# A change to a kernel

A Trainium2 kernel in Tile. Each change is traced through the code before it is run; then its result is given, and at the end why.

## The inputs

From the reference program:

~~~python
D_MODEL = 1024
BATCH = 1
SEQ = 256
DEPTH = 2
GRID_W = 64
CTX_LEN = 256
EPS = 1e-6
HA = 4
DKA = 128
DVA = 128
CONV_K = 3
CHUNK_A = 64
HB = 4
DKB = 64
DVB = 128
GATE_RANK = 16
GATE_NORM = 16.0
CHUNK_B = 16
HC = 4
DKC = 64
DVC = 128
Q_BLOCK = 128
ROPE_THETA = 10000.0
D_FF = 2816
N_EXPERTS = 8
TOP_K = 2
N_DENSE = (DEPTH + 1) // 2
N_MOE = DEPTH // 2
CONV_CH = 2 * HA * DKA + HA * DVA
IN_SIZES = (HA * DKA, HA * DKA, HA * DVA, HA * DVA, 2 * HA, 2 * HA,
            HB * DKB, HB * DKB, HB * DVB, HB * DVB, 2 * GATE_RANK,
            2 * HC * DKC, 2 * HC * DKC, HC * DVC,
            3 * D_MODEL)
IN_COLS = sum(IN_SIZES)
kernel_name = 'hybrid_deltanet_gla_diffattn_moe_dit'
_drawn_inputs = setup_inputs
def setup_inputs(seed: int = 0) -> dict:
    key = jax.random.key(seed)
    ks = iter(jax.random.split(key, 40))
    f32 = jnp.float32
    def nrm(shape, scale):
        return jax.random.normal(next(ks), shape, f32) * scale
    def gain(shape):
        return 1.0 + nrm(shape, 0.02)
    dt = jnp.exp(jax.random.uniform(next(ks), (DEPTH, 2, HA), f32, math.log(1e-3), math.log(1e-1)))
    return {
        'x': nrm((BATCH, SEQ, D_MODEL), 1.0),
        'c': nrm((BATCH, D_MODEL), 1.0),
        'ctx': nrm((BATCH, CTX_LEN, D_MODEL), 1.0),
        'c_ctx': nrm((D_MODEL,), 1.0),
        'w_mod': nrm((DEPTH, D_MODEL, 6 * D_MODEL), 0.5 * D_MODEL ** -0.5),
        'b_mod': nrm((DEPTH, 6 * D_MODEL), 0.01),
        'norm1_g': gain((DEPTH, D_MODEL)),
        'norm2_g': gain((DEPTH, D_MODEL)),
        'w_in': nrm((DEPTH, D_MODEL, IN_COLS), D_MODEL ** -0.5),
        'conv_a': nrm((DEPTH, CONV_K, CONV_CH), CONV_K ** -0.5),
        'a_log': jnp.log(jax.random.uniform(next(ks), (DEPTH, 2, HA), f32, 1.0, 16.0)),
        'dt_bias': dt + jnp.log(-jnp.expm1(-dt)),
        'gn_a': gain((DEPTH, DVA)),
        'w_gate2': nrm((DEPTH, 2, GATE_RANK, HB * DKB), GATE_RANK ** -0.5),
        'b_gate': nrm((DEPTH, 2, HB * DKB), 0.1),
        'gn_b': gain((DEPTH, DVB)),
        'lam_c': nrm((DEPTH, 4, DKC), 0.1),
        'gn_c': gain((DEPTH, DVC)),
        'w_o_a': nrm((DEPTH, HA * DVA, D_MODEL), (HA * DVA) ** -0.5),
        'w_o_b': nrm((DEPTH, HB * DVB, D_MODEL), (HB * DVB) ** -0.5),
        'w_o_c': nrm((DEPTH, HC * DVC, D_MODEL), (HC * DVC) ** -0.5),
        'w_out': nrm((DEPTH, D_MODEL, D_MODEL), D_MODEL ** -0.5),
        'ffn_w1': nrm((N_DENSE, D_MODEL, D_FF), D_MODEL ** -0.5),
        'ffn_w3': nrm((N_DENSE, D_MODEL, D_FF), D_MODEL ** -0.5),
        'ffn_w2': nrm((N_DENSE, D_FF, D_MODEL), D_FF ** -0.5),
        'router_w': nrm((N_MOE, D_MODEL, N_EXPERTS), D_MODEL ** -0.5),
        'moe_w1': nrm((N_MOE, N_EXPERTS, D_MODEL, D_FF), D_MODEL ** -0.5),
        'moe_w3': nrm((N_MOE, N_EXPERTS, D_MODEL, D_FF), D_MODEL ** -0.5),
        'moe_w2': nrm((N_MOE, N_EXPERTS, D_FF, D_MODEL), D_FF ** -0.5),
        'final_g': gain((D_MODEL,)),
    }
def setup_inputs(seed=0):
    import zlib
    import numpy as np
    out = dict(_drawn_inputs(seed))
    spreads = {}
    factors = {'norm1_g': 4.164,
     'norm2_g': 8.078,
     'gn_a': 6.517,
     'b_gate': 3.369,
     'gn_b': 5.965,
     'gn_c': 47.56,
     'final_g': 8.472}
    for name, (base, spread) in spreads.items():
        noise = np.random.default_rng([zlib.crc32(name.encode()), seed]).standard_normal(out[name].shape)
        drawn = base * np.exp(spread * noise) if base else spread * noise
        out[name] = __import__('jax').numpy.asarray(drawn.astype(out[name].dtype))
    for name, factor in factors.items():
        out[name] = (out[name] * factor).astype(out[name].dtype)
    return out
~~~

## The kernel

This version passes the check below. Parts that the changes do not touch are left out, as marked.

~~~python
import math
from contextlib import ExitStack
import numpy as np
import concourse.bass as bass
import concourse.tile as tile
from concourse import mybir
F32 = mybir.dt.float32
F32R = mybir.dt.float32r
U8 = mybir.dt.uint8
I32 = mybir.dt.int32
AF = mybir.ActivationFunctionType
OP = mybir.AluOpType
AX = mybir.AxisListType
DM = 1024
NT = 512
EPS = 1e-6
LEVELS = (64, 32, 16, 8, 4, 2, 1)
N_RAW = 3
N_CH, N_SM, N_SD, N_HL = 13, 8, 6, 3
MOE_RAW = (1, 0, 0)
MOE_PART = 3
MOE_PRE, MOE_AT = 6, 0
def _fm(a, k):
    return a.reshape(k, 128, a.shape[-1]).transpose(1, 0, 2)
def _rows(v):
    return np.broadcast_to(v.reshape(1, -1), (128, v.size))
PAR = {}
def _par_cols():
    o = 0
    sizes = [("cc", 16), ("fin", 8), ("rout", 64)]
    for l in range(2):
        sizes += [(f"bmod{l}", 48), (f"n1{l}", 8), (f"n2{l}", 8), (f"conv{l}", 36), (f"gna{l}", 1),
                  (f"gnb{l}", 1), (f"gnc{l}", 1), (f"alog{l}", 8), (f"dtb{l}", 8), (f"lam{l}", 4)]
    for n, s in sizes:
        PAR[n] = (o, o + s)
        o += s
    return o
PAR_W = _par_cols()
CST = {}
for _i, (_n, _s) in enumerate([("ident", 128), ("tri0", 128), ("tri1", 128), ("neg0", 128),
                               ("neg1", 128), ("perm", 128), ("iota", 128), ("cos", 256), ("sin", 256), ("e8", 8), ("sum4", 2)]):
    _o = max([v[1] for v in CST.values()], default=0)
    CST[_n] = (_o, _o + _s)
CST_W = max(v[1] for v in CST.values())
def _constants():
    t = np.arange(128)[:, None]
    x = np.arange(128)[None, :]
    c = np.zeros((128, CST_W), np.float32)
    def put(n, v):
        a, b = CST[n]
        c[:v.shape[0], a:b] = v
    put("ident", (t == x).astype(np.float32))
    put("tri0", (t <= x).astype(np.float32))
    put("tri1", (t >= x).astype(np.float32))
    put("neg0", np.where(t <= x, 0.0, -1000.0))
    put("neg1", np.where(t >= x, 0.0, -1000.0))
    put("sum4", (t % 32 == np.arange(2)[None, :]).astype(np.float32))
    put("iota", np.broadcast_to(x, (128, 128)).astype(np.float32))
    put("e8", np.broadcast_to(8.0 - np.arange(8), (128, 8)).astype(np.float32))
    perm = np.zeros((128, 128), np.float32)
    for m in range(128):
        if m % 32 < 16:
            perm[m + 16, m] = -1.0
        else:
            perm[m - 16, m] = 1.0
    put("perm", perm)
    tok = np.arange(256)
    inv = (np.float32(10000.0) ** (-np.arange(16, dtype=np.float32) / np.float32(16))).astype(np.float32)
    row = (tok // 64).astype(np.float32)
    col = (tok % 64).astype(np.float32)
    ang = np.zeros((128, 256), np.float32)
    for p in range(128):
        ang[p] = (row if p % 64 < 32 else col) * inv[p % 16]
    put("cos", np.cos(ang))
    put("sin", np.sin(ang))
# ... lines 76 to 94 left out
UNITS = ([(0, i) for i in range(2)] + [(512, i) for i in range(2)] + [(1024, i) for i in range(2)]
# ... lines 96 to 98 left out
U_QA, U_KA, U_VA, U_ZA, U_QB, U_KB, U_RB, U_QC, U_KC, U_VB, U_VC, U_G = 0, 2, 4, 6, 8, 9, 10, 12, 14, 16, 18, 20
# ... lines 100 to 105 left out
    def put(n, v):
        p, q = PAR[n]
        par[:, p:q] = v.reshape(128, q - p)
# ... lines 109 to 159 left out
class Prog:
    def __init__(self, tc, I, out, es, dbg=None, stop=None):
        self.tc, self.nc, self.I, self.out, self.dbg, self.stop = tc, tc.nc, I, out, dbg, stop
        self.cp = es.enter_context(tc.tile_pool(name="cst", bufs=1))
        self.st = es.enter_context(tc.tile_pool(name="stream", bufs=1))
        self.wk = es.enter_context(tc.tile_pool(name="work", bufs=1))
        self.pp = es.enter_context(tc.tile_pool(name="psum", bufs=1, space=bass.MemoryType.PSUM))
    def ch(self, shape, name, dt=F32):
        return self.wk.tile([128] + shape, dt, name=name, tag="c", bufs=N_CH)
    def sm(self, shape, name, dt=F32):
        return self.wk.tile([128] + shape, dt, name=name, tag="s", bufs=N_SM)
    def sd(self, shape, name, dt=F32):
        return self.wk.tile([128] + shape, dt, name=name, tag="d", bufs=N_SD)
    def ti(self, shape, name, dt=F32):
        return self.wk.tile([128] + shape, dt, name=name, tag="t", bufs=9)
    def pm(self, shape=(512,), name="pm"):
        return self.pp.tile([128] + list(shape), F32, name=name, tag="mm", bufs=3)
    def pq(self, shape=(512,), name="pq"):
        return self.pp.tile([128] + list(shape), F32, name=name, tag="q", bufs=5)
    def con(self, shape, name, dt=F32):
        return self.cp.tile(shape, dt, name=name, bufs=1)
    def dump(self, name, ap):
        if self.dbg is not None and name in self.dbg:
            self.nc.sync.dma_start(self.dbg[name], ap)
    def load(self, src, shape, tag="raw"):
        n = shape[0]
        if tag == "raw":
            r = self.st.tile([128] + shape, F32, name="raw", tag="raw", bufs=N_RAW)
        else:
            r = self.ch(shape, "rawc")
        self.nc.sync.dma_start(r, src.rearrange("p (a b) -> p a b", a=n))
        return r
    def part(self, v):
        nc = self.nc
        h = self.st.tile(list(v.shape), F32R, name="whi", tag="hi", bufs=N_HL)
        l = self.st.tile(list(v.shape), F32R, name="wlo", tag="lo", bufs=N_HL)
        nc.scalar.copy(h, v)
        nc.vector.tensor_sub(l, v, h.bitcast(F32))
        return h, l
    def split(self, hi, lo, src, n_src=None):
        self.nc.scalar.copy(hi, src)
        self.nc.vector.tensor_sub(lo, src, hi.bitcast(F32))
    def mm3(self, p, wh, wl, ah, al, first, last):
        mm = self.nc.tensor.matmul
        mm(p, wh, ah, start=first, stop=False)
        mm(p, wh, al, start=False, stop=False)
        mm(p, wl, ah, start=False, stop=last)
    def setup(self):
        nc, I = self.nc, self.I
        par = self.con([128, PAR_W], "par")
        nc.sync.dma_start(par[:, :PAR["bmod1"][0]], I["par"][:, :PAR["bmod1"][0]])
        self.P = lambda n: par[:, PAR[n][0]:PAR[n][1]]
# ... lines 212 to 230 left out
    def setup2(self):
        nc, I = self.nc, self.I
        nc.sync.dma_start(self.par[:, PAR["bmod1"][0]:], I["par"][:, PAR["bmod1"][0]:])
        mk = self.con([128, 900], "mk", U8)
        r = self.st.tile([128, 900], F32, name="raw", tag="raw", bufs=N_RAW)
# ... lines 236 to 240 left out
        for d in range(2):
            r = self.st.tile([128, 1152], F32, name="raw", tag="raw", bufs=N_RAW)
            nc.sync.dma_start(r, I["wl"][:, d])
            nc.scalar.copy(wl[:, d], r)
        self.wl = wl
        self.rt = self.con([128, 2, 8, 8], "rt", F32R)
# ... lines 247 to 264 left out
    def mod_unit(self, l, u, tag="raw"):
        nc = self.nc
        w = self.load(self.I["wmod"][l, u], [8, 256], tag)
        p = self.pm()
        for k in range(8):
            j = 32 * (k % 4)
            nc.tensor.matmul(p[j:j + 32, :256], self.cs[:, 2 * k:2 * k + 32], w[:, k], start=k < 4, stop=k >= 4)
        r = self.sd([256], "modr")
        nc.scalar.copy(r, p[:, :256])
        return l, u, r
    def mod_put(self, l, u, r):
        nc = self.nc
        q = self.pm()
        for a in range(2):
            nc.tensor.matmul(q[:, 2 * a:2 * a + 2], r[:, a * 128:(a + 1) * 128], self.C("sum4"), start=True, stop=True)
        b = self.P(f"bmod{l}")[:, 2 * u:2 * u + 2]
        nc.vector.tensor_add(self.mod[l][:, 2 * u:2 * u + 2, :], q[:, :4].rearrange("p (a b) -> p a b", a=2),
                             b[:, :, None].to_broadcast([128, 2, 2]))
    def mods(self, units, tag="raw"):
        prev = None
        for l, u in units:
            cur = self.mod_unit(l, u, tag)
            if prev:
                self.mod_put(*prev)
            prev = cur
            yield
        self.mod_put(*prev)
    def mod_a(self, l, i, k0=0, k1=8):
        nc = self.nc
        if (l, i) not in self.A:
            self.A[l, i] = self.con([128, 8, 2], f"A{l}{i}")
        s = (1 if i == 1 else 4) * 8
        n = k1 - k0
        nc.vector.scalar_tensor_tensor(self.A[l, i][:, k0:k1], self.mod[l][:, s + k0:s + k1], 1.0,
                                       self.P(f"n{i}{l}")[:, k0:k1, None].to_broadcast([128, n, 2]),
                                       op0=OP.add, op1=OP.mult)
    def exp_tables(self):
        self.tc.keep_in_program_order(self.nc.scalar.preload_act_table_set("natural_log_exp_and_others"))
    def sigmoid(self, dst, x):
        nc = self.nc
        nc.scalar.activation(dst, x, AF.Exp, scale=-1.0)
        nc.scalar.activation(dst, dst, AF.Ln, bias=self.one)
        nc.scalar.activation(dst, dst, AF.Exp, scale=-1.0)
    def rstd(self, ps, n, scale, bias=None):
        nc = self.nc
        t = self.sd([512], "rs")
        nc.scalar.activation(t[:, :n], ps, AF.Ln, bias=self.eps, scale=scale)
        nc.scalar.activation(t[:, :n], t[:, :n], AF.Exp, bias=self.zero if bias is None else bias, scale=-0.5)
        return t
    def norm_stats(self, x):
        nc = self.nc
        p = self.pq()
        for k in range(0, 8, 2):
            sq = self.sd([2, 256], "sq")
            nc.scalar.activation(sq, x[:, k:k + 2], AF.Square)
            for a in range(2):
                nc.tensor.matmul(p[:, :256], self.ones, sq[:, a], start=k + a == 0, stop=k + a == 7)
        return self.rstd(p[:, :256], 256, 1.0 / DM)
    def norm_only(self, xs):
        r = self.norm_stats(xs)
        for k in range(0, 8, 2):
            self.nc.vector.tensor_mul(xs[:, k:k + 2], xs[:, k:k + 2], r[:, None, :256].to_broadcast([128, 2, 256]))
    def norm_mod(self, l, i, x, c0, normed=False):
        nc = self.nc
        A = self.A[l, i]
        s = 0 if i == 1 else 24
        B = self.mod[l][:, s:s + 8]
        n = 512 - c0
        per = 2048 // n
        HH, HL = [], []
        for H, nm in ((HH, "hh"), (HL, "hl")):
# ... lines 336 to 340 left out
        for k in range(8):
            for (a, m, xs), r in zip(halves, rs):
# ... lines 343 to 348 left out
                nc.scalar.activation(HH[k][:, v], t[:, :256], AF.Identity, bias=B[:, k, m:m + 1],
                                     scale=A[:, k, m:m + 1])
                nc.vector.tensor_scalar(t[:, :256], t[:, :256], A[:, k, m:m + 1], B[:, k, m:m + 1],
                                        op0=OP.mult, op1=OP.add)
                nc.vector.tensor_sub(HL[k][:, v], t[:, :256], HH[k][:, v].bitcast(F32))
        return HH, HL
    def proj(self, l, u, H, c0=0, c1=512):
        hh, hl = H
        w = self.load(self.I["win"][l, u], [8, 256])
        for c in range(2):
            wh, wl = self.part(w[:, :, c * 128:(c + 1) * 128])
            p = self.pm()
            for k in range(8):
                self.mm3(p[:, :c1 - c0], wh[:, k], wl[:, k], hh[k][:, c0:c1], hl[k][:, c0:c1], k == 0, k == 7)
            yield p[:, :c1 - c0]
        next(self.todo, None)
    def proj_tok(self, l, u, H, dst):
        nc = self.nc
        hh, hl = H
        for c in range(2):
            w = self.load(self.I["win"][l, u + c], [8, 256])
            ws = [self.part(w[:, 4 * j:4 * j + 4]) for j in range(2)]
            for t in range(4):
                p = self.pm()
                s = slice(t * 128, (t + 1) * 128)
                for k in range(8):
                    wh, wl = ws[k // 4]
                    self.mm3(p[:, :256], hh[k][:, s], hl[k][:, s], wh[:, k % 4], wl[:, k % 4], k == 0, k == 7)
                nc.scalar.copy(dst[:, t, c * 256:(c + 1) * 256], p[:, :256])
            next(self.todo, None)
    def a_proj(self, l, H):
        nc = self.nc
        conv = self.P(f"conv{l}").rearrange("p (c k) -> p c k", k=3)
        T = {}
        for n, u0, c0 in (("k", U_KA, 0), ("v", U_VA, 0), ("q", U_QA, 256 * l)):
            nt = 512 - c0
            T[n] = self.ch([4, nt], n + "T")
            ct = {"q": 0, "k": 4, "v": 8}[n]
            for u in range(2):
                for c, p in enumerate(self.proj(l, u0 + u, H, c0)):
                    h = 2 * u + c
                    w = conv[:, ct + h]
                    acc = self.sm([512], "cv")
                    nc.scalar.activation(acc[:, :nt], p, AF.Copy, scale=w[:, 1:2])
                    av = acc[:, :nt].rearrange("p (s t) -> p s t", t=256)
                    pv = p.rearrange("p (s t) -> p s t", t=256)
                    nc.vector.scalar_tensor_tensor(av[:, :, 1:], pv[:, :, :255], w[:, 0:1], av[:, :, 1:],
                                                   op0=OP.mult, op1=OP.add)
                    nc.vector.scalar_tensor_tensor(av[:, :, :255], pv[:, :, 1:], w[:, 2:3], av[:, :, :255],
                                                   op0=OP.mult, op1=OP.add)
                    d = T[n][:, h]
                    self.sigmoid(d, acc[:, :nt])
                    nc.vector.tensor_mul(d, d, acc[:, :nt])
                    if n != "v":
                        sq = self.sd([512], "sq")
                        nc.scalar.activation(sq[:, :nt], d, AF.Square)
                        ps = self.pq()
                        nc.tensor.matmul(ps[:, :nt], self.ones, sq[:, :nt], start=True, stop=True)
                        rs = self.rstd(ps[:, :nt], nt, 1.0, self.lnq if n == "q" else None)
                        nc.vector.tensor_mul(d, d, rs[:, :nt])
        self.T = T
    def small_proj(self, l, H):
# ... lines 411 to 416 left out
        smt = self.con([48, 512], "smt")
        nc.scalar.copy(smt, p[:48])
        self.glr = smt
        q = self.pq((4, 48))
        for t in range(4):
            nc.tensor.transpose(q[:, t], smt[:, t * 128:(t + 1) * 128], self.C("ident")[:48, :48])
        X = self.sm([4, 16], "X")
# ... lines 424 to 427 left out
        nc.scalar.activation(ab, X, AF.Abs)
        nc.scalar.activation(ab, ab, AF.Exp, scale=-1.0)
        nc.scalar.activation(ab, ab, AF.Ln, bias=self.one)
        nc.vector.scalar_tensor_tensor(X, X, 0.0, ab, op0=OP.max, op1=OP.add)
# ... lines 432 to 436 left out
        D = {n: self.con([128, 2, 4, 4], n) for n in ("beta", "gc", "negc", "bk", "egl")}
        nc.scalar.activation(D["beta"], X[:, :, 0:8].rearrange("p t (d h) -> p d t h", d=2), AF.Exp, scale=-1.0)
        gd = g.rearrange("p t (d h) -> p d t h", d=2)
        c = self.pq((2, 2, 4, 4))
# ... lines 441 to 451 left out
    def a_rows(self, d, tt):
        R = self.pq((4, 128), "R")
        for h in range(4):
            self.nc.tensor.transpose(R[:, h], self.D["gc"][:, d, tt, h:h + 1].to_broadcast([128, 128]),
                                     self.C("ident"))
        return R
    def a_decay(self, d, tt, R):
        nc = self.nc
        E = self.sm([4, 128], "E")
        for h in range(4):
            nc.vector.scalar_tensor_tensor(E[:, h], R[:, h], self.D["gc"][:, d, tt, h:h + 1], self.C(f"neg{d}"),
                                           op0=OP.subtract, op1=OP.min)
        nc.scalar.activation(E, E, AF.Exp)
        return E
    def a_prep(self, l):
        nc, T, D = self.nc, self.T, self.D
        s = {"U": [self.ch([16, 128], f"U{d}") for d in range(2)], "v": self.ch([4, 4, 128], "vtok")}
        for tt in range(4):
            cs = slice(tt * 128, (tt + 1) * 128)
            p = self.pq((4, 128), "tp")
            for h in range(4):
                nc.tensor.transpose(p[:, h], T["v"][:, h, cs], self.C("ident"))
            nc.scalar.copy(s["v"][:, tt], p)
        for tt in range(4):
            cs = slice(tt * 128, (tt + 1) * 128)
            G = self.pq((4, 128), "G")
            for h in range(4):
                nc.tensor.matmul(G[:, h], T["k"][:, h, cs], T["k"][:, h, cs], start=True, stop=True)
            for d in range(2):
                E = self.a_decay(d, tt, self.a_rows(d, tt))
                for h in range(4):
                    nc.vector.scalar_tensor_tensor(s["U"][d][:, 4 * tt + h], G[:, h], D["beta"][:, d, tt, h:h + 1],
                                                   E[:, h], op0=OP.mult, op1=OP.mult)
        return s
    def a_inv(self, s):
        nc = self.nc
        U = s["U"]
        W1 = self.ch([2, 32, 32], "W1")
        W2 = self.ch([2, 32, 32], "W2")
        Dg, M, N, Y = W1[:, 0], W1[:, 1], W2[:, 0], W2[:, 1]
        nc.gpsimd.memset(Y, 0.0)
        nc.gpsimd.memset(Y.rearrange("p i j -> p (i j)")[:, 0:1024:33], 1.0)
        quad = [slice(b * 32, (b + 1) * 32) for b in range(4)]
        for d in range(2):
            for b, r in enumerate(quad):
# ... lines 497 to 499 left out
                else:
                    nc.scalar.copy(dst, src)
        nc.vector.transpose(M, Dg)
        dmb = self.dmask[:, :, None].to_broadcast([128, 32, 32])
        nc.scalar.copy(N, M)
        nc.vector.copy_predicated(N, dmb, M.rearrange("p i j -> p j i"))
        for c in range(31):
# ... lines 507 to 512 left out
        Z, Ps, Qs = M, Dg, N
        nc.scalar.copy(Z, Y)
        nc.vector.copy_predicated(Z, dmb, Y.rearrange("p i j -> p j i"))
        nc.vector.transpose(Ps, Z)
        nc.vector.transpose(Qs, Z.rearrange("p i j -> p j i"))
        for d in range(2):
            for b, r in enumerate(quad):
                dst, src = U[d][r, :, r], Ps[r, :, 16 * d:16 * d + 16].rearrange("p i m -> p m i")
                if b % 2:
                    nc.vector.tensor_copy(dst, src)
                else:
                    nc.scalar.copy(dst, src)
        Q = W1.rearrange("p a i j -> p (a i j)").rearrange("p (d m j) -> p d m j", d=2, m=16)
        nc.gpsimd.memset(Q, 0.0)
        for d in range(2):
            for b, r in enumerate(quad):
                c = slice((b % 2) * 32, (b % 2) * 32 + 32)
                dst, src = Q[r, d, :, c], Qs[r, :, 16 * d:16 * d + 16].rearrange("p i m -> p m i")
                if b % 2:
                    nc.vector.tensor_copy(dst, src)
                else:
                    nc.scalar.copy(dst, src)
        mm = nc.tensor.matmul
        for size in (32, 64):
            nm = 512 // size
            for m0 in range(0, 16, nm):
                for d in range(2):
                    ms = range(m0, m0 + nm)
                    mv = slice(m0, m0 + nm)
                    v = self.pq((nm, size), "v")
                    x = self.pq((nm, size), "x")
                    V = self.sm([nm, size], "V")
                    rng = []
                    for pr in range(64 // size):
                        r0 = pr * 2 * size
                        lo, hi = slice(r0, r0 + size), slice(r0 + size, r0 + 2 * size)
                        J, K = (lo, hi) if d == 0 else (hi, lo)
                        rng.append((J, K, slice(J.start % 64, J.start % 64 + size)))
                    for J, K, qj in rng:
                        for n, m in enumerate(ms):
                            mm(v[K, n], U[d][J, m, K], Q[J, d, m, qj], start=True, stop=True)
                        nc.scalar.copy(V[K], v[K])
                    for J, K, qj in rng:
                        for n, m in enumerate(ms):
                            mm(x[J, n], V[K, n], U[d][K, m, K], start=True, stop=True)
                        nc.vector.tensor_scalar(U[d][J, mv, K], x[J], -1.0, None, op0=OP.mult)
                    if size == 32:
                        J, K, qj = rng[d]
                        y = self.pq((nm, size), "y")
                        for n, m in enumerate(ms):
                            mm(y[K, n], U[d][K, m, K], V[K, n], start=True, stop=True)
                        nc.scalar.activation(Q[K, d, mv, qj], y[K], AF.Copy, scale=-1.0)
    def a_scan(self, l, s):
        nc, D, T = self.nc, self.D, self.T
        t0 = 2 * l
        ktok = self.ch([4, 4, 128], "ktok")
        oT = self.ch([4, 512 - 256 * l], "oTa")
        mm = nc.tensor.matmul
        bc = lambda n, d, tt: D[n][:, d, tt][:, :, None].to_broadcast([128, 4, 128])
        S = [None, None]
        wT = {}
        for tt in (0, 1, 3, 2):
            p = self.pq((4, 128), "tp")
            for h in range(4):
                nc.tensor.transpose(p[:, h], T["k"][:, h, tt * 128:(tt + 1) * 128], self.C("ident"))
            nc.scalar.copy(ktok[:, tt], p)
        order = [[0, 1, 2, 3], [1, 0, 3, 2]]
        def wt(i, d):
            tt = order[d][i]
            X = self.sm([4, 128], "Xs")
            nc.vector.tensor_mul(X, s["U"][d][:, 4 * tt:4 * tt + 4], bc("negc", d, tt))
            p = self.pq((4, 128), "w")
            for h in range(4):
                mm(p[:, h], ktok[:, tt, h], X[:, h], start=True, stop=True)
            wT[d] = self.sm([4, 128], "wT")
            nc.scalar.copy(wT[d], p)
        for i in range(4):
            for d in range(2):
                tt = order[d][i]
                out = tt >= t0
                qs = slice((tt - t0) * 128, (tt - t0 + 1) * 128)
                if i:
                    wt(i, d)
                V = self.pq((4, 128), "V")
                for h in range(4):
                    mm(V[:, h], s["U"][d][:, 4 * tt + h], s["v"][:, tt, h], start=True, stop=not i)
                    if i:
                        mm(V[:, h], wT[d][:, h], S[d][:, h], start=False, stop=True)
                if i < 3:
                    vk = self.sm([4, 128], "vk")
                    nc.vector.tensor_mul(vk, V, bc("bk", d, tt))
                    sp = self.pq((4, 128), "sp")
                    for h in range(4):
                        mm(sp[:, h], ktok[:, tt, h], vk[:, h], start=True, stop=True)
                if out:
                    vn = self.sm([4, 128], "vn")
                    nc.vector.tensor_mul(vn, V, bc("beta", d, tt))
                    R = self.a_rows(d, tt)
                    AT = self.a_decay(d, tt, R)
                    QK = self.pq((4, 128), "QK")
                    for h in range(4):
                        mm(QK[:, h], T["k"][:, h, tt * 128:(tt + 1) * 128], T["q"][:, h, qs], start=True, stop=True)
                    nc.vector.tensor_mul(AT, QK, AT)
                    if i:
                        qe = self.sm([4, 128], "qe")
                        nc.scalar.activation(qe, R, AF.Exp)
                        nc.vector.tensor_mul(qe, qe, T["q"][:, :, qs])
                    o = self.pq((4, 128), "o")
                    for h in range(4):
                        if i:
                            mm(o[:, h], S[d][:, h], qe[:, h], start=True, stop=False)
                        mm(o[:, h], vn[:, h], AT[:, h], start=not i, stop=True)
                    if i % 2 == 0:
                        nc.scalar.copy(oT[:, :, qs], o)
                    else:
                        nc.vector.tensor_add(oT[:, :, qs], oT[:, :, qs], o)
                if i < 3:
                    Sn = self.sm([4, 128], "S")
                    if not i:
                        nc.scalar.copy(Sn, sp)
                    else:
                        for h in range(4):
                            nc.vector.scalar_tensor_tensor(Sn[:, h], S[d][:, h], D["egl"][:, d, tt, h:h + 1],
                                                           sp[:, h], op0=OP.mult, op1=OP.add)
                    S[d] = Sn
        return oT
    def head_out(self, l, oT, gn, H, u, name):
        nc = self.nc
        c0 = 256 * l
        n = 512 - c0
        if l == 0:
            yh = self.ch([4, 512], "yh", F32R)
            yl = self.ch([4, 512], "yl", F32R)
        else:
            y = self.ch([2, 4, 256], "yhl", F32R)
            yh, yl = y[:, 0], y[:, 1]
        for h in range(4):
            o = oT[:, h]
            if u is not None and h % 2 == 0:
                pz = self.proj(l, u + h // 2, H, c0)
            sq = self.sd([512], "sq")
            nc.scalar.activation(sq[:, :n], o, AF.Square)
            ps = self.pm()
            nc.tensor.matmul(ps[:, :n], self.ones, sq[:, :n], start=True, stop=True)
            if u is None:
                rs = self.rstd(ps[:, :n], n, 1.0 / 128)
                nc.vector.scalar_tensor_tensor(o, o, gn, rs[:, :n], op0=OP.mult, op1=OP.mult)
            else:
                pv = next(pz)
                z = self.sd([512], "z")
                nc.scalar.activation(z[:, :n], pv, AF.Exp, scale=-1.0)
                nc.vector.scalar_tensor_tensor(o, o, gn, pv, op0=OP.mult, op1=OP.mult)
                nc.scalar.activation(z[:, :n], z[:, :n], AF.Ln, bias=self.one)
                nc.scalar.activation(sq[:, :n], ps[:, :n], AF.Ln, bias=self.eps, scale=1.0 / 128)
                nc.vector.scalar_tensor_tensor(z[:, :n], sq[:, :n], 0.5, z[:, :n], op0=OP.mult, op1=OP.add)
                nc.scalar.activation(z[:, :n], z[:, :n], AF.Exp, scale=-1.0)
                nc.vector.tensor_mul(o, o, z[:, :n])
            self.split(yh[:, h], yl[:, h], o)
        if self.dbg is not None and f"{name}{l}" in self.dbg:
            nc.sync.dma_start(self.dbg[f"{name}{l}"][:, :, c0:512], oT)
        return yh, yl
    def delta(self, l, H):
        self.small_proj(l, H)
        self.a_proj(l, H)
        s = self.a_prep(l)
        self.qkB, self.vB = self.ch([2, 2, 512], "qkB"), self.ch([4, 512], "vB")
        self.a_inv(s)
        return self.a_scan(l, s)
    def gla_proj(self, l, H):
        nc = self.nc
        q0 = 256 * l
        qk = self.qkB
        for n, u, c0, sc in ((0, U_QB, q0, 0.125), (1, U_KB, 0, 1.0)):
            for c, p in enumerate(self.proj(l, u, H, c0)):
                nc.scalar.activation(qk[:, n, c, c0:512], p, AF.Copy, scale=sc)
        vB = self.vB
        self.proj_tok(l, U_VB, H, vB)
        return qk, vB
    def gla(self, l, H, qkv):
        nc = self.nc
        mm = nc.tensor.matmul
        qk, vB = qkv
        oT = self.ch([4, 512 - 256 * l], "oTb")
        S = [None, None]
        G = {}
        bg = self.con([128, 512], "bg")
        nc.sync.dma_start(bg, self.I["bg"][l])
        w2 = self.con([32, 512], "w2t")
        nc.sync.dma_start(w2, self.I["w2g"][:, l * 512:(l + 1) * 512])
        def logdecay(tt):
            p = self.pq()
            nc.tensor.matmul(p, self.glr[0:32, tt * 128:(tt + 1) * 128], w2,
                             start=True, stop=True)
            x = self.sm([512], "gx")
            nc.vector.tensor_add(x, p, bg)
            e = self.sm([512], "ge")
            nc.scalar.activation(e, x, AF.Abs)
            nc.scalar.activation(e, e, AF.Exp, scale=-1.0)
            nc.scalar.activation(e, e, AF.Ln, bias=self.one)
            nc.vector.scalar_tensor_tensor(x, x, 0.0, e, op0=OP.min, op1=OP.subtract)
            self.split(gg[:, tt % 2, 0], gg[:, tt % 2, 1], x)
            G[tt] = gg[:, tt % 2]
        for g in range(2):
            out = l == 0 or g == 1
            gg = self.ch([2, 2, 512], "gg", F32R)
            logdecay(2 * g)
            logdecay(2 * g + 1)
            for i in range(2):
                first = g == 0 and i == 0
                last = g == 1 and i == 1
                for d in range(2):
                    t = i if d == 0 else 1 - i
                    tt = 2 * g + t
                    cs = slice(tt * 128, (tt + 1) * 128)
                    Sn = None if last else self.sm([2, 128], "Sb")
                    q = [qk[:, 0, hp, cs] for hp in range(2)]
                    k = [qk[:, 1, hp, cs] for hp in range(2)]
                    rows = [slice(0, 64), slice(64, 128)]
                    egl = [None, None]
                    kq = self.sm([4, 128], "kq")
                    kt, qe = [kq[:, 0], kq[:, 1]], [kq[:, 2], kq[:, 3]]
                    if out:
                        AT = self.sm([2, 2, 128], "ATb")
                        if d:
                            nc.gpsimd.memset(AT, 0.0)
                        for a, r in enumerate(rows if d == 0 else ()):
                            p = self.pq((2, 128), "dg")
                            for hp in range(2):
                                mm(p[:, hp], k[hp][r], q[hp][r], start=True, stop=True)
                            nc.vector.scalar_tensor_tensor(AT[:, :, a], p, 2.0,
                                                           self.C("ident")[:, None].to_broadcast([128, 2, 128]),
                                                           op0=OP.mult, op1=OP.mult)
                    for j, (c0, c1) in enumerate(((0, 3), (3, 6), (6, 9)) if out else ((0, 2),)):
                        FK, FQ = [None, None], [None, None]
                        for hp in range(2):
                            gs = slice(d * 256 + hp * 128, d * 256 + (hp + 1) * 128)
                            f = self.pq((3, 128), "F")
                            w = self.wl[:, d, c0 * 128:c1 * 128]
                            fv = f[:, :c1 - c0]
                            mm(fv, G[tt][:, 0, gs], w, start=True, stop=False)
                            mm(fv, G[tt][:, 1, gs], w, start=False, stop=True)
                            F = self.sm([3, 128], "Fe")
                            nc.scalar.activation(F[:, :c1 - c0], fv, AF.Exp, scale=1.0 / 16)
                            if j == 0:
                                if not last:
                                    kg = self.sm([128], "kg")
                                    nc.vector.tensor_mul(kg, k[hp], F[:, 1])
                                    tp = self.pq((128,), "tp")
                                    nc.tensor.transpose(tp, kg, self.C("ident"))
                                    nc.scalar.copy(kt[hp], tp)
                                    egl[hp] = self.ti([1], "eglb")
                                    nc.gpsimd.tensor_copy(egl[hp], F[:, 0, 127:128] if d == 0 else F[:, 0, 0:1])
                                if out and not first:
                                    nc.vector.tensor_mul(qe[hp], q[hp], F[:, 0])
                            if out:
                                ls = ((0,), (1, 2, 3), (4, 5, 6))[j]
                                n = len(ls)
                                Fj = F[:, 2:3] if j == 0 else F
                                FQ[hp] = self.sm([3, 2, 64], "zq")
                                for a, r in enumerate(rows):
                                    nc.gpsimd.memset(FQ[hp][rows[1 - a], :n, a], 0.0)
                                    for x, li in enumerate(ls):
                                        side = lambda v: v[r].rearrange("p (n t s) -> p n t s", t=2,
# ... lines 776 to 794 left out
                    if out:
                        for a, r in enumerate(rows):
                            o = self.pq((2, 128), "ob")
                            for hp in range(2):
                                h = 2 * hp + a
                                mm(o[:, hp], vB[:, tt, h * 128:(h + 1) * 128], AT[:, hp, a], start=True, stop=first)
                                if not first:
                                    mm(o[:, hp], S[d][r, hp], qe[hp][r], start=False, stop=True)
                            ov = oT[:, a:4:2, cs.start - 256 * l:cs.stop - 256 * l]
                            if i == 0:
                                nc.scalar.copy(ov, o)
                            else:
                                nc.vector.tensor_add(ov, ov, o)
                    if not last:
                        sp = self.pq((2, 128), "sp")
                        for hp in range(2):
                            for a, r in enumerate(rows):
                                h = 2 * hp + a
                                mm(sp[r, hp], kt[hp][:, r], vB[:, tt, h * 128:(h + 1) * 128], start=True, stop=True)
                            if first:
                                nc.scalar.copy(Sn[:, hp], sp[:, hp])
                            else:
                                nc.vector.scalar_tensor_tensor(Sn[:, hp], S[d][:, hp], egl[hp], sp[:, hp],
                                                               op0=OP.mult, op1=OP.add)
                    S[d] = Sn
        return oT
    def diff_proj(self, l, H):
        nc = self.nc
        q0 = 256 * l
        mm = nc.tensor.matmul
        T = []
        for n, u0, c0, sc in (("q", U_QC, q0, 0.125), ("k", U_KC, 0, 1.0)):
            t = self.ch([4, 512 - c0], n + "C")
            T.append(t)
            for u in range(2):
                for c, p in enumerate(self.proj(l, u0 + u, H, c0)):
                    h = 2 * u + c
                    if c0 == 0:
                        nc.scalar.activation(t[:, h, 0:256], p[:, 0:256], AF.Copy, scale=sc)
                    raw = self.sd([256], "ra")
                    nc.scalar.activation(raw, p[:, 256 - c0:512 - c0], AF.Copy, scale=sc)
                    pp = self.pm()
                    mm(pp[:, :256], self.C("perm"), raw, start=True, stop=True)
                    r2 = self.sd([256], "rb")
                    nc.vector.tensor_mul(r2, pp[:, :256], self.C("sin"))
                    nc.vector.tensor_mul(raw, raw, self.C("cos"))
                    nc.vector.tensor_add(t[:, h, 256 - c0:512 - c0], raw, r2)
        q, k = T
        vC = self.ch([4, 512], "vC")
        self.proj_tok(l, U_VC, H, vC)
        return q, k, vC
    def diff(self, l, H, qkv):
        nc = self.nc
        mm = nc.tensor.matmul
        q, k, vC = qkv
        oT = self.ch([4, 512 - 256 * l], "oTc")
        for qt in range(2 * l, 4):
            nk = 256 if qt < 2 else 512
            cs = slice((qt - 2 * l) * 128, (qt - 2 * l + 1) * 128)
            o = self.pq((4, 128), "oc")
            for h in range(4):
                E, r = [], self.ti([4], "r")
                for m in range(2):
                    ms = slice(64 * m, 64 * m + 64)
                    p = self.pq()
                    mm(p[:, :nk], q[ms, h, cs], k[ms, h, :nk], start=True, stop=True)
                    nc.vector.tensor_reduce(r[:, m:m + 1], p[:, :nk], axis=AX.X, op=OP.max)
                    nc.vector.tensor_scalar(r[:, m:m + 1], r[:, m:m + 1], -1.0, None, op0=OP.mult)
                    e = self.sm([512], "e")
                    nc.scalar.activation(e[:, :nk], p[:, :nk], AF.Exp, bias=r[:, m:m + 1],
                                         accum_out=r[:, 2 + m:3 + m])
                    E.append(e[:, :nk])
                nc.vector.reciprocal(r[:, 2:4], r[:, 2:4])
                nc.vector.tensor_mul(r[:, 3:4], r[:, 3:4], self.nlam[l])
                nc.vector.tensor_scalar(E[0], E[0], r[:, 2:3], None, op0=OP.mult)
                nc.vector.scalar_tensor_tensor(E[0], E[1], r[:, 3:4], E[0], op0=OP.mult, op1=OP.add)
                tp = self.pq((4, 128), "tp")
                for j in range(nk // 128):
                    nc.tensor.transpose(tp[:, j], E[0][:, j * 128:(j + 1) * 128], self.C("ident"))
                PT = self.sm([4, 128], "PT")
                nc.scalar.copy(PT[:, :nk // 128], tp[:, :nk // 128])
                for j in range(nk // 128):
                    mm(o[:, h], vC[:, j, h * 128:(h + 1) * 128], PT[:, j], start=j == 0, stop=j == nk // 128 - 1)
            nc.scalar.copy(oT[:, :, cs], o)
        return oT
    def residual(self, x, k, p, c0, gate):
        nc = self.nc
        for a, b, m in ((0, 256, 1), (256, 512, 0)):
            if a < c0:
                continue
            xv = x[a // 256][:, k]
            nc.vector.scalar_tensor_tensor(xv, p[:, a - c0:b - c0], gate[:, k, m:m + 1], xv, op0=OP.mult, op1=OP.add)
    def merge(self, l, j, H, y, m):
        nc = self.nc
        c0 = 256 * l
        n = 512 - c0
        yh, yl = y
        for pr in range(4):
            sg = []
            for c, p in enumerate(self.proj(l, U_G + 3 * pr + j, H, c0)):
                s = self.sd([512], "sg")
                self.sigmoid(s[:, :n], p)
                sg.append(s[:, :n])
            w = self.load(self.I["wo"][l, pr, j], [4, 256])
            for c in range(2):
                wh, wl = self.part(w[:, :, c * 128:(c + 1) * 128])
                p = self.pm()
                for i in range(4):
                    self.mm3(p[:, :n], wh[:, i], wl[:, i], yh[:, i], yl[:, i], i == 0, i == 3)
                mv = m[2 * pr + c]
                if j == 0:
                    nc.vector.tensor_mul(mv, sg[c], p[:, :n])
                else:
                    nc.vector.tensor_mul(sg[c], sg[c], p[:, :n])
                    nc.gpsimd.tensor_add(mv, mv, sg[c])
    def wide(self, l, name, dt=F32):
        n = 512 - 256 * l
        per = 2048 // n
        ts = [self.ch([per, n], name, dt) for _ in range(8 // per)]
        return [ts[k // per][:, k % per] for k in range(8)]
    def mix_out(self, l, m, x):
        c0 = 256 * l
        n = 512 - c0
        mh, ml = self.wide(l, "mh", F32R), self.wide(l, "ml", F32R)
        for k in range(8):
            self.split(mh[k], ml[k], m[k])
# ... lines 921 to 955 left out
    def route(self, H):
# ... lines 957 to 965 left out
        lt = self.sm([256], "lt")
        nc.scalar.copy(lt[:8], p[:8, :256])
        q = self.pq((2, 8))
        for t in range(2):
            nc.tensor.transpose(q[:, t], lt[:8, t * 128:(t + 1) * 128], self.C("ident")[:8, :8])
        R = {n: self.con([128, 2, 8], n) for n in ("lg", "oh1", "oh2", "sel", "gate", "pos")}
# ... lines 972 to 1009 left out
        for n, h in enumerate((hh, hl)):
            t_ = self.ch([2, 1024], "ht", F32R)
            for t in range(2):
                for j in range(2):
                    p = self.pq((4, 128))
                    for k in range(4):
                        nc.tensor.transpose(p[:, k], h[4 * j + k][:, t * 128:(t + 1) * 128].bitcast(F32),
                                            self.C("ident"))
                    copy = nc.vector.tensor_copy if j else nc.scalar.copy
                    copy(t_[:, t, j * 512:(j + 1) * 512], p.rearrange("p a b -> p (a b)"))
            ht.append(t_)
        self.ht = ht
    def moe_loads(self, n):
        for _ in range(n):
            src, shape = next(self.srcs)
            tag = "raw" if MOE_RAW[self.n_raw] else "c"
            self.n_raw = (self.n_raw + 1) % len(MOE_RAW)
            self.asked.append(self.load(src, shape, tag))
    def moe_next(self):
        if not self.asked:
            self.moe_loads(1)
        return self.asked.pop(0)
    def moe_start(self):
        def srcs():
            I, prev = self.I, None
            for e in range(8):
                for fb in range(11):
                    for j in range(2):
                        yield I["m13"][e, fb, j], [4, 512]
                    if prev:
                        yield I["m2"][prev], [2, 1024]
                    prev = e, fb
            yield I["m2"][prev], [2, 1024]
# ... lines 1043 to 1045 left out
    def part_moe(self, v):
        self.n_part = (self.n_part + 1) % (N_HL + len(self.places))
        if self.n_part < N_HL:
            return self.part(v)
        t = self.places[self.n_part - N_HL]
        h, l = (t[:, i].rearrange("p (a b) -> p a b", a=v.shape[1]) if len(v.shape) == 3 else t[:, i]
                for i in range(2))
        self.split(h, l, v)
        return h, l
    def experts(self, base, x):
# ... lines 1056 to 1061 left out
        HG = [[[self.sm([2, 256], "hg", F32R) for _ in range(4)] for _ in range(2)], None]
        def gather(e):
# ... lines 1064 to 1070 left out
            for a in range(2):
                for t in range(2):
                    nc.tensor.transpose(p[:, a, t * 128:(t + 1) * 128], oh[:, t, a].bitcast(F32), self.C("ident"))
            nc.scalar.copy(ohT, p)
            q = self.pm((2,))
            for a in range(2):
# ... lines 1077 to 1086 left out
            for k in range(0, 8, 2):
                for n in range(2):
# ... lines 1089 to 1096 left out
                    else:
                        nc.scalar.copy(hg[n][k // 2], p)
                yield
        def up(e, fb):
# ... lines 1101 to 1114 left out
        def down(e, fb, s):
# ... lines 1116 to 1120 left out
            m = self.sd([2, 2, 128], "mt", F32R)
            nc.scalar.copy(m[:, 0], tp)
            nc.vector.tensor_sub(m[:, 1], tp, m[:, 0].bitcast(F32))
            w = self.moe_next()
# ... lines 1125 to 1147 left out
        G, Y = {}, {}
# ... lines 1149 to 1156 left out
                prev = (e, fb, s)
                if e == 0 and MOE_AT <= fb < MOE_AT + MOE_PART:
                    self.places.append(self.ch([2, 1024], "wp", F32R))
                if fb == 2 and e:
                    back(e - 1)
                if fb == 4 and e % 2 and e < 7:
                    nxt = gather(e + 1)
                if nxt:
                    next(nxt, None)
            if e == 6 and not base:
                R["cnt"] = self.con([128, 1], "cnt", I32)
                self.tc.keep_in_program_order(nc.vector.tensor_copy(R["cnt"], R["most"]))
        down(*prev)
        back(7)
    def moe(self, x, H):
        nc, tc = self.nc, self.tc
        self.route(H)
        self.experts(0, x)
        self.final(x)
        with tc.If(nc.values_load(self.R["cnt"][0:1, 0:1], min_val=0, max_val=256) > 128):
            self.moe_start()
            self.experts(128, x)
            self.final(x)
    def load_x(self):
        x = [self.ch([8, 256], f"x{j}") for j in range(2)]
        for j in range(2):
            self.nc.sync.dma_start(x[j], self.I["x"][j])
        return x
    def run(self):
        nc = self.nc
        self.setup()
        x = None
        todo = self.mods([(0, 4 * (i % 2) + i // 2) for i in range(8)], "c")
        for i, _ in enumerate(todo):
            if i == 0:
                x = self.load_x()
            if i in (1, 2):
                self.norm_only(x[i - 1])
            if i and i % 2 == 0:
                self.mod_a(0, 1, i - 2, i)
        self.mod_a(0, 1, 6, 8)
        for l in range(2):
            H = self.norm_mod(l, 1, x, 0, l == 0)
            if l == 0:
                self.setup2()
            if self.stop == "norm":
                break
            oa = self.delta(l, H)
            self.todo = self.mods([(l, u) for u in range(8, 24)] + [(1, u) for u in range(8)] * (l == 0))
            qkv = self.gla_proj(l, H)
            ob = self.gla(l, H, qkv)
            y = self.head_out(l, oa, self.P(f"gna{l}"), H, U_ZA, "a")
            if self.stop == "a":
                break
            m = self.wide(l, "m")
            self.merge(l, 0, H, y, m)
            qkv = self.diff_proj(l, H)
            oc = self.diff(l, H, qkv)
            y = self.head_out(l, ob, self.P(f"gnb{l}"), H, U_RB, "b")
            if self.stop == "b":
                break
            self.merge(l, 1, H, y, m)
            y = self.head_out(l, oc, self.A["gnc", l], H, None, "c")
            if self.stop == "c":
                break
            self.merge(l, 2, H, y, m)
            if l == 0:
                x = self.load_x()
            for _ in self.todo:
                pass
            self.mod_a(l, 2)
            if l == 0:
                self.mod_a(1, 1)
            self.mix_out(l, m, x)
            for j in range(2):
                self.dump(f"xm{l}{j}", x[j])
            if self.stop == "merge":
                break
            if l == 0:
                H = self.norm_mod(l, 2, x, 0)
                self.ffn(x, H)
                for j in range(2):
                    self.dump(f"xf{j}", x[j])
                self.exp_tables()
                if self.stop == "l0":
                    break
            else:
                H = self.norm_mod(l, 2, x, 256)
                self.moe_start()
                self.moe_loads(MOE_PRE)
                self.moe(x[1], H)
    def final(self, x):
        nc = self.nc
        self.exp_tables()
        rs = self.norm_stats(x)
        o = self.ch([8, 256], "o")
        for k in range(8):
            nc.vector.scalar_tensor_tensor(o[:, k], x[:, k], self.P("fin")[:, k:k + 1], rs[:, :256],
                                           op0=OP.mult, op1=OP.mult)
            if k % 2:
                nc.sync.dma_start(self.out[:, k - 1:k + 1], o[:, k - 1:k + 1])
def program(tc, I, out, dbg=None, stop=None):
    with ExitStack() as es:
        Prog(tc, I, out, es, dbg, stop).run()
def kernel(**inputs):
    import concourse.bacc as _bacc
    from concourse.bass_utils import run_bass_kernel_spmd as _run
# ... lines 1264 to 1266 left out
    for name, a in packed.items():
        a = np.ascontiguousarray(a)
        arrays[f"in_{name}_dram"] = a
        args[name] = nc.dram_tensor(f"in_{name}_dram", a.shape, mybir.dt.from_np(a.dtype), kind="ExternalInput").ap()
    out = nc.dram_tensor("out_0_dram", (128, 8, 256), F32, kind="ExternalOutput").ap()
    with tile.TileContext(nc) as tc:
        program(tc, args, out)
    r = _run(nc, [arrays], core_ids=[0])
# ... lines 1275 to 1277 left out
~~~

## The check

Each version is built for the chip and then run in the instruction-level simulator with its race detector on. The run must end, and the outputs must be finite and agree with the reference within bounds. A version can fail by a data race, a semaphore race, a deadlock, NaN or inf, wrong values, a read of memory that it has not written, or a refusal by the build. The simulator fills memory that was never written with NaN and refuses most reads of bytes that still belong to an earlier tile. Tile gives a tile its slot at its first write; tiles of one tag take their slots in the order in which the code first writes them, while other ready work may be reordered; a deadlock over slots is found when the kernel is built. The race detector takes semaphore waits and drains, with what follows from them, as order. Queue order serves between TensorE's matmuls and transposes, except in the row-tile case below; on another engine it does not order a compute instruction's write after an earlier compute instruction's read, whatever the distance. It also counts as data races, when nothing orders them, two engines on one PSUM bank and 32-partition quadrant, reads included; two matmuls from different row tiles of one tiling mode into one bank and quadrant; and two Pool instructions in which different Q7 cores both read or both write the same 16 partitions, the cores being counted from each operand's start partition. A wait on an engine's compute instruction covers its earlier compute instructions. Most reads of SBUF or PSUM bytes last written under another tensor's name are refused, padding included.

## Change 1, to the kernel above

~~~diff
--- before.py
+++ after.py
@@ -15,8 +15,8 @@
 NT = 512
 EPS = 1e-6
 LEVELS = (64, 32, 16, 8, 4, 2, 1)
-N_RAW = 3
-N_CH, N_SM, N_SD, N_HL = 13, 8, 6, 3
+N_RAW = 2
+N_CH, N_SM, N_SD, N_HL = 14, 8, 6, 3
 MOE_RAW = (1, 0, 0)
 MOE_PART = 3
 MOE_PRE, MOE_AT = 6, 0
@@ -561,7 +561,7 @@
                         y = self.pq((nm, size), "y")
                         for n, m in enumerate(ms):
                             mm(y[K, n], U[d][K, m, K], V[K, n], start=True, stop=True)
-                        nc.scalar.activation(Q[K, d, mv, qj], y[K], AF.Copy, scale=-1.0)
+                        self.inv = nc.scalar.activation(Q[K, d, mv, qj], y[K], AF.Copy, scale=-1.0)
     def a_scan(self, l, s):
         nc, D, T = self.nc, self.D, self.T
         t0 = 2 * l
@@ -571,11 +571,13 @@
         bc = lambda n, d, tt: D[n][:, d, tt][:, :, None].to_broadcast([128, 4, 128])
         S = [None, None]
         wT = {}
+        self.first = None
         for tt in (0, 1, 3, 2):
             p = self.pq((4, 128), "tp")
             for h in range(4):
                 nc.tensor.transpose(p[:, h], T["k"][:, h, tt * 128:(tt + 1) * 128], self.C("ident"))
-            nc.scalar.copy(ktok[:, tt], p)
+            with self.tc.issue_after(self.inv.ins):
+                nc.scalar.copy(ktok[:, tt], p)
         order = [[0, 1, 2, 3], [1, 0, 3, 2]]
         def wt(i, d):
             tt = order[d][i]
@@ -623,7 +625,9 @@
                             mm(o[:, h], S[d][:, h], qe[:, h], start=True, stop=False)
                         mm(o[:, h], vn[:, h], AT[:, h], start=not i, stop=True)
                     if i % 2 == 0:
-                        nc.scalar.copy(oT[:, :, qs], o)
+                        ins = nc.scalar.copy(oT[:, :, qs], o)
+                        if self.first is None:
+                            self.first = ins
                     else:
                         nc.vector.tensor_add(oT[:, :, qs], oT[:, :, qs], o)
                 if i < 3:
@@ -676,6 +680,8 @@
         self.a_proj(l, H)
         s = self.a_prep(l)
         self.qkB, self.vB = self.ch([2, 2, 512], "qkB"), self.ch([4, 512], "vB")
+        self.nc.gpsimd.tensor_copy(self.qkB[:, 0, 0, 0:1], s["v"][:, 3, 0, 0:1])
+        self.nc.gpsimd.tensor_copy(self.vB[:, 0, 0:1], s["v"][:, 3, 0, 0:1])
         self.a_inv(s)
         return self.a_scan(l, s)
     def gla_proj(self, l, H):
@@ -1204,13 +1210,14 @@
             oa = self.delta(l, H)
             self.todo = self.mods([(l, u) for u in range(8, 24)] + [(1, u) for u in range(8)] * (l == 0))
             qkv = self.gla_proj(l, H)
-            ob = self.gla(l, H, qkv)
-            y = self.head_out(l, oa, self.P(f"gna{l}"), H, U_ZA, "a")
-            if self.stop == "a":
-                break
-            m = self.wide(l, "m")
-            self.merge(l, 0, H, y, m)
-            qkv = self.diff_proj(l, H)
+            with self.tc.issue_after(self.first.ins):
+                ob = self.gla(l, H, qkv)
+                y = self.head_out(l, oa, self.P(f"gna{l}"), H, U_ZA, "a")
+                if self.stop == "a":
+                    break
+                m = self.wide(l, "m")
+                self.merge(l, 0, H, y, m)
+                qkv = self.diff_proj(l, H)
             oc = self.diff(l, H, qkv)
             y = self.head_out(l, ob, self.P(f"gnb{l}"), H, U_RB, "b")
             if self.stop == "b":
~~~

### Trace

1. Hunks in diff order.
   - `N_RAW` 3 to 2 and `N_CH` 13 to 14: slot counts of tags "raw" and "c".
   - `a_inv`: the return value of the size-32 ScalarE `activation` into `Q` is kept as `self.inv`.
   - `a_scan`: `self.first = None`. The four `ktok` copies stand in `issue_after(self.inv.ins)`. The first `copy` into `oT` is kept as `self.first`.
   - `delta`: two Pool `tensor_copy` of one column from `s["v"]` into `qkB` and `vB`, before `a_inv`.
   - `run`: `gla`, `head_out` "a", `merge` 0 and `diff_proj` stand in `issue_after(self.first.ins)`.

2. Space. The largest raw tile is `[8, 256]` F32, 8192 bytes per partition; the others are 900 and 1152 words. The largest printed "c" tiles, such as `[16,128]`, `[4,4,128]`, `[4,512]` and `[2,2,512]`, are each 2048 words, 8192 bytes. The change is -8192 + 8192 = 0 bytes, so the total is unchanged.

3. Do two raw slots suffice? `proj` loads one `w` and finishes both halves before `next(self.todo, None)` loads another. `proj_tok` takes one load per `c`. `merge` loads `wo` after its `proj` loop is exhausted. `head_out` reaches its second `next(pz)` before a new `proj`. `mod_unit` reads its `w` at once, and `setup2` copies each `r` before the next, as far as printed. None of these holds three at one time.

4. Raw in the MoE. `MOE_RAW = (1, 0, 0)` and `MOE_PRE` = 6 give raw, c, c, raw, c, c if the unseen start value of `n_raw` is 0; any six consecutive loads hold exactly two raw in any case. A seventh load may be the third raw. It waits for readers of the first, which `moe_next` hands out in order, and those readers need only hi/lo or `places`. Between the preload and `experts` stands `route`, partly left out; its printed tiles are sm, pq, con and ch, and `ht` takes two "c". The body of `ffn` is left out, so its raw use cannot be counted.

5. Slots "c", layer 0, at the new Pool writes. `H` at n = 512 has per = 4, so two tiles each for hh and hl: 4. `T` k, q: 2 (v dies after its transposes). U0, U1, vtok: 3. That makes 9; with `qkB`, `vB` 11; with W1, W2 13; `ktok` 14. `oTa` follows when W2 or W1 is released. `x` is not live here, since `load_x` is called again before `mix_out`.

6. Layer 1, the tighter case. `residual` skips a = 0 when c0 = 256, so `x[0]` dies after `norm_mod`, but `x[1]` lives. H 4, `x[1]` 1, k and q 2, U0, U1 and vtok 3: 10. With `qkB` and `vB` 12, with W1 and W2 exactly 14. Is `ktok` then stuck? W2 holds N and Y; their last readers are the copies from `Qs` into Q, ahead of the size loops. W2 is released without needing `ktok`. `oTa` takes W1's slot once the last matmul on `Q` at size 64 has read it. None of these releases depends on `ktok` or `oTa`. The omitted `a_inv` lines stand inside loops over these views.

7. After the scan starts in layer 1: 12 + `ktok` + `oTa` = 14. In `gla` the first "c" write is `gg`, since `oTb` is first written at g = 1. `gg` needs one of k, q, U0, U1, vtok or ktok to be released. The scan's "s" and "q" tiles are first written before gla's, in code order, so the scan finishes without `gg`. In layer 0 the scan holds 13, `gg` is the 14th and `oTb` waits likewise. No cycle results.

8. Later peaks. Layer 0 at `diff_proj`: H 4, oTb 1, yh/yl 2, m 2, q/k/vC 3 = 12, then `oTc` 13. In the MoE "c" has one slot more than before and its share of loads is unchanged.

9. Who writes the source of the new Pool copies? `s["v"][:, 3, 0, 0:1]` is `[128, 1]`, filled by `nc.scalar.copy(s["v"][:, tt], p)` at tt = 3. The targets `qkB[:, 0, 0, 0:1]` and `vB[:, 0, 0:1]` are `[128, 1]` F32 in SBUF, legal for Pool. Both copies read the same partitions from partition 0, so each Q7 core reads its own 16.

10. Does the dummy value survive into a result? `vB` is overwritten by `proj_tok` over all t and both halves. `qkB` in layer 0 is overwritten from column 0. In layer 1 `qk[:, 0, c, 256:512]` leaves column 0 of q alone. `q` there is read under `if out`, so only at g = 1, columns 256 to 511. The printed reads (`dg`, `qe`) keep to that, so the value is never used. The ScalarE writes that overwrite the column of the Pool write are tracked dependencies on one tile and get a semaphore.

11. Slot reuse by Pool: could Pool have read the slot earlier, with only queue order before the new write? `merge` has `nc.gpsimd.tensor_add(mv, mv, sg[c])` on `m`, but `split` reads `m` on ScalarE and VectorE afterwards, and the release waits on all accessors. That orders the new write.

12. `self.inv`. At size 32, nm = 16, so m0 = 0 only, d = 0 then 1; the last assignment is d = 1. It is a ScalarE instruction ahead of `a_scan` in code. The `ktok` copies are later ScalarE instructions, so the edge points forward. Their `tp` banks come after the size-64 banks of tag "q" in code order. No instruction of the size-64 stage needs `ktok`, so no cycle forms.

13. `self.first`. Layer 0: i = 0, d = 0, tt = 0, out is true, copy kept. Layer 1: t0 = 2; i = 0 and 1 visit tt 0 and 1, not out; i = 2, d = 0, tt = 2 gives the copy. It is never None at `run`. The edges reach only later ScalarE instructions of the block, the resumed `todo` ones included, and `first` depends on none of them.

14. Could a NoSync edge hide a needed wait? `head_out` reads `oT` on ScalarE through `AF.Square`, and `first` wrote part of it. Every column of `oT` is rewritten at odd i by `nc.vector.tensor_add(oT[:, :, qs], ...)`: layer 0 tt 1, 0, 3, 2; layer 1 tt 3, 2. The Square therefore waits on VectorE, whose adds waited on the copy. For `inv`, the region of `Q` is next read by TensorE, and a `ktok` in that slot waits for those matmuls. Neither order rests on the NoSync edge.

15. The `break` inside the `with` is taken only with `stop` set. The form `.ins` on a returned instruction is not shown elsewhere in the printed code, a small doubt.

16. Weighing. Values do not change, space is equal, and the new order edges point forward. The riskiest new access is the early first write of `qkB` and `vB` in layer 1, which brings "c" to exactly 14. It is closed by W2's last read, the `Qs` copies into `Q`, before `ktok` needs a slot. What remains is the unseen raw use of `ffn`. The forecast is a pass.

Verdict before the run: it passes the check (chance of passing: 84 in 100).

### Result

The version passed the check.

## Why change 1 passed

A near version deadlocked:

~~~text
DeadlockException: Deadlock detected!
Tile W1_10061 (needed by I-10065, InstTensorCopy from kernel.py::501) is waiting for a slot of tag 'c' of pool 'work' (bufs=13); all of that tag's slots are held by U0_9890, U1_9891, W2_10062, hh_9174, hh_9175, hl_9176, hl_9177, kT_9367, qT_9705, qkB_10057, vB_10058, vtok_9892, x1_6550.
Tile whi_12085 (needed by I-12087, InstTensorCopy from kernel.py::196) is waiting for a slot of tag 'hi' of pool 'stream' (bufs=3); all of that tag's slots are held by whi_11954, whi_11997, whi_12042.
[cut]
~~~

From that version to this one:

~~~diff
--- before.py
+++ after.py
@@ -16,6 +16,6 @@
 EPS = 1e-6
 LEVELS = (64, 32, 16, 8, 4, 2, 1)
-N_RAW = 3
-N_CH, N_SM, N_SD, N_HL = 13, 8, 6, 3
+N_RAW = 2
+N_CH, N_SM, N_SD, N_HL = 14, 8, 6, 3
 MOE_RAW = (1, 0, 0)
 MOE_PART = 3
@@ -562,5 +562,5 @@
                         for n, m in enumerate(ms):
                             mm(y[K, n], U[d][K, m, K], V[K, n], start=True, stop=True)
-                        nc.scalar.activation(Q[K, d, mv, qj], y[K], AF.Copy, scale=-1.0)
+                        self.inv = nc.scalar.activation(Q[K, d, mv, qj], y[K], AF.Copy, scale=-1.0)
     def a_scan(self, l, s):
         nc, D, T = self.nc, self.D, self.T
@@ -577,5 +577,6 @@
             for h in range(4):
                 nc.tensor.transpose(p[:, h], T["k"][:, h, tt * 128:(tt + 1) * 128], self.C("ident"))
-            nc.scalar.copy(ktok[:, tt], p)
+            with self.tc.issue_after(self.inv.ins):
+                nc.scalar.copy(ktok[:, tt], p)
         order = [[0, 1, 2, 3], [1, 0, 3, 2]]
         def wt(i, d):
@@ -721,7 +722,6 @@
             out = l == 0 or g == 1
             gg = self.ch([2, 2, 512], "gg", F32R)
-            with self.tc.issue_after(self.first.ins):
-                logdecay(2 * g)
-                logdecay(2 * g + 1)
+            logdecay(2 * g)
+            logdecay(2 * g + 1)
             for i in range(2):
                 first = g == 0 and i == 0
@@ -1211,11 +1211,12 @@
             self.todo = self.mods([(l, u) for u in range(8, 24)] + [(1, u) for u in range(8)] * (l == 0))
             qkv = self.gla_proj(l, H)
-            ob = self.gla(l, H, qkv)
-            y = self.head_out(l, oa, self.P(f"gna{l}"), H, U_ZA, "a")
-            if self.stop == "a":
-                break
-            m = self.wide(l, "m")
-            self.merge(l, 0, H, y, m)
-            qkv = self.diff_proj(l, H)
+            with self.tc.issue_after(self.first.ins):
+                ob = self.gla(l, H, qkv)
+                y = self.head_out(l, oa, self.P(f"gna{l}"), H, U_ZA, "a")
+                if self.stop == "a":
+                    break
+                m = self.wide(l, "m")
+                self.merge(l, 0, H, y, m)
+                qkv = self.diff_proj(l, H)
             oc = self.diff(l, H, qkv)
             y = self.head_out(l, ob, self.P(f"gnb{l}"), H, U_RB, "b")
~~~

The tightest place is layer 1 in `a_inv`. The two new Pool copies give `qkB` and `vB` their slots before `W1` and `W2`. At that point tag "c" holds four hh/hl tiles, `x1`, `kT`, `qT`, `U0`, `U1`, `vtok`, `qkB` and `vB`. That is 12, and `W2` and `W1` make exactly 14. `N_CH ... = 14` supplies the last slot.

The near version had 13 slots. Its message lists the same 12 tiles plus `W2_10062` as holders, with `W1_10061` waiting. `U0`, `U1` and `W2` are still needed by the inversion, `kT`, `qT` and `vtok` by the scan, the hh/hl tiles by `gla_proj` and later projections, and `x1` by `residual`; `qkB` and `vB` are released only after their last reads in `gla`. So no slot could come free. The `whi` line is likely a consequence.

After the inversion `ktok` is the next first write. It can use the slot of `W2`, whose last readers are the `Qs` copies. `N_RAW` = 2 pays for the added slot at 8192 bytes each, and the printed raw users are consumed in order.

The rule comes from the task's check text and the message: a tile takes its slot at its first write, in code order within a tag. Without the early copies, `qkB` and `vB` are first written after `W1` and `W2`. The `issue_after` edges point forward on ScalarE and close no cycle. Their separate effect was not run.

On a chip. No chip run of this version is shown, and a pass in the simulator leaves that open.

The trace in hindsight. The forecast was right. Step 6 decided it: 10 tiles, 12 with `qkB` and `vB`, 14 with `W1` and `W2`, the set that the message names.

Step 2 is false in "the others are 900 and 1152 words": `load` also makes raw tiles `[4, 256]` (1024 words) and `[4, 512]` (2048 words). The maximum stays 8192 bytes, so the space sum holds.

Step 4 rested on left-out lines for `ffn`, `route` and the start of `n_raw`; step 6 partly on left-out lines of `a_inv`. The pass settles that two raw slots build and run, and that `.ins` on a returned instruction works, which step 15 doubted.

To carry over. When an early write makes a tile take its slot before temporaries of the same tag, list every live tile of that tag at each later first write, in the layer that keeps the most alive, and compare the count with `bufs`.
